# A change to a kernel

A Trainium2 kernel in raw Bass. Each change is traced through the code before it is run; then its result is given, and at the end why.

## The inputs

From the reference program:

~~~python
D_MODEL = 1024
BATCH = 1
SEQ = 2048
DEPTH = 1
CHUNK = 64
Q_BLOCK = 128
N_MEM = 256
EPS = 1e-6
ROPE_THETA = 500000.0
SB_HEADS = 8
SB_HEAD_DIM = D_MODEL // 16
SB_WIDTH = SB_HEADS * SB_HEAD_DIM
DF_HEADS = 4
DF_QK_DIM = D_MODEL // 32
DF_V_DIM = 2 * DF_QK_DIM
DF_WIDTH = DF_HEADS * DF_V_DIM
DF_ROT_DIMS = DF_QK_DIM // 4
MEM_HEADS = 4
MEM_HEAD_DIM = D_MODEL // 16
MEM_WIDTH = MEM_HEADS * MEM_HEAD_DIM
MIX_WIDTH = SB_WIDTH + DF_WIDTH + MEM_WIDTH
PROJ_SIZES = (SB_WIDTH, SB_WIDTH, SB_WIDTH, SB_WIDTH,
              2 * DF_HEADS * DF_QK_DIM, 2 * DF_HEADS * DF_QK_DIM,
              DF_WIDTH, DF_WIDTH,
              MEM_WIDTH, MEM_WIDTH)
PROJ_WIDTH = sum(PROJ_SIZES)
kernel_name = 'hymba_stickbreak_diffattn_memxattn_block'
_drawn_inputs = setup_inputs
def setup_inputs(seed: int = 0) -> dict:
    key = jax.random.key(seed)
    ks = jax.random.split(key, 12)
    f32 = jnp.float32
    x = jax.random.normal(ks[0], (BATCH, SEQ, D_MODEL), f32)
    mem = jax.random.normal(ks[1], (BATCH, N_MEM, D_MODEL), f32)
    offset = jax.random.randint(ks[2], (BATCH, 1), 0, 4096, dtype=jnp.int32)
    positions = (offset + jnp.arange(SEQ, dtype=jnp.int32)[None, :]).astype(jnp.int32)
    w_in = jax.random.normal(ks[3], (DEPTH, D_MODEL, PROJ_WIDTH), f32) * D_MODEL ** -0.5
    w_mem_kv = jax.random.normal(ks[4], (DEPTH, D_MODEL, 2 * MEM_WIDTH), f32) * D_MODEL ** -0.5
    w_out = jax.random.normal(ks[5], (DEPTH, MIX_WIDTH, D_MODEL), f32) * MIX_WIDTH ** -0.5
    g_pre = 1.0 + 0.02 * jax.random.normal(ks[6], (DEPTH, D_MODEL), f32)
    g_post = 1.0 + 0.02 * jax.random.normal(ks[7], (DEPTH, D_MODEL), f32)
    g_mem = 1.0 + 0.02 * jax.random.normal(ks[8], (DEPTH, D_MODEL), f32)
    g_subln = 1.0 + 0.02 * jax.random.normal(ks[9], (DEPTH, DF_V_DIM), f32)
    df_lambda = 0.1 * jax.random.normal(ks[10], (DEPTH, 4, DF_QK_DIM), f32)
    return {'x': x, 'mem': mem, 'positions': positions, 'w_in': w_in, 'w_mem_kv': w_mem_kv,
            'w_out': w_out, 'g_pre': g_pre, 'g_post': g_post, 'g_mem': g_mem,
            'g_subln': g_subln, 'df_lambda': df_lambda}
def setup_inputs(seed=0):
    import zlib
    import numpy as np
    out = dict(_drawn_inputs(seed))
    spreads = {}
    factors = {'g_post': 4.056, 'g_mem': 8.0, 'g_subln': 5.688, 'df_lambda': 4.744}
    for name, (base, spread) in spreads.items():
        noise = np.random.default_rng([zlib.crc32(name.encode()), seed]).standard_normal(out[name].shape)
        drawn = base * np.exp(spread * noise) if base else spread * noise
        out[name] = __import__('jax').numpy.asarray(drawn.astype(out[name].dtype))
    for name, factor in factors.items():
        out[name] = (out[name] * factor).astype(out[name].dtype)
    return out
~~~

## The kernel

This version passes the check below. Parts that the changes do not touch are left out, as marked.

~~~python
from contextlib import ExitStack
import math
import numpy as np
import concourse.bass as bass
from concourse import mybir
F32 = mybir.dt.float32
F32R = mybir.dt.float32r
BF16 = mybir.dt.bfloat16
I32 = mybir.dt.int32
ACT = mybir.ActivationFunctionType
ALU = mybir.AluOpType
AXX = mybir.AxisListType.X
P = 128
D = 1024
S = 2048
DC = D // P
SB = S // P
TQ = 512
NT = S // TQ
NMEM = 256
EPS = 1e-6
HD = 64
SB_H, DF_H, M_H = 8, 4, 4
DQ = 32
V_W = (SB_H + DF_H) * HD
WIDE, NARROW = 256, 128
N_V, N_G = V_W // WIDE, D // WIDE
C_SB = N_V + N_G
# ... lines 29 to 45 stand in the diff
X_SLOT = (-1, -1, 1, 2, 4, 5, 7, 8, 11, 12, 13, 16, 18, 19, 20, 21, 23, 24, 25, 26, 28, 29, 30, 31)
X_AT = {s: [e for e in range(len(X_ITEMS)) if X_SLOT[e] == s] for s in range(-3, 40)}
X_D = [e for e, item in enumerate(X_ITEMS) if item[0] == "d"]
# ... lines 49 to 53 left out
GROUPS = (4, 4, 3, 3, 3)
# ... lines 55 to 61 stand in the diff
def df_units(s):
    h, big, small = df_pair(s)
    return ([(big, first, first, keys, m) for m in range(2) for first, keys in ((0, KEYS), (KEYS, (big + 1) * P - KEYS))]
            + [(small, (big + 1) * P, 0, (small + 1) * P, m) for m in range(2)])
def df_blocks(s, g):
    h, big, small = df_pair(s)
# ... lines 68 to 73 left out
def build(nc, x, mem, positions, w_wide, w_narrow, w_out, g_pre, g_post, g_mem, g_subln,
          df_lambda, const_sq, const_col, out):
    ctx = ExitStack()
    with ctx:
        def sb(name, shape, dt, stack=ctx):
            return stack.enter_context(nc.sbuf_tensor(name, shape, dt))
        def sem(name):
            return ctx.enter_context(nc.semaphore(name))
        def dram(name, shape):
            return nc.dram_tensor(name, shape, F32, kind="Internal").ap()
        v_scr = dram("v_scr", (SB_H + DF_H, S, HD))
        gate_scr = dram("gate_scr", (S, D))
        y_scr = dram("y_scr", (S, D))
# ... lines 87 to 93 stand in the diff
        df_mask_qk = sb("df_mask_qk", [P, P], BF16)
        small = sb("small", [P, 256], F32)
        invf = small[:, 0:1]
        lam = small[:, 1:2]
        qk_scale = sb("qk_scale", [P, 1], F32)
        w_raw = sb("w_raw", [P, DC * WIDE], F32)
        with ExitStack() as a:
            p2 = sb("p2", [P, 2, PAIR], F32, a)
            at = sb("at", [P, 3, TQ], F32, a)
            osb = sb("osb", [P, 2, 4, HD], F32, a)
# ... lines 104 to 111 stand in the diff
        ps = ctx.enter_context(nc.psum_tensor("ps", [P, 8, 512], F32))
        with ExitStack() as first:
            ht_hi = sb("ht_hi", [P, DC, S], F32R, first)
            ht_lo = sb("ht_lo", [P, DC, S], F32R, first)
            with ExitStack() as a:
# ... lines 117 to 133 stand in the diff
                vm = sb("vm", [P, 2, M_H * HD], F32, a)
                with ExitStack() as b:
# ... lines 136 to 160 left out
        def w_lo(cols, dc):
            return w_hl[:, (DC + dc) * cols:(DC + dc + 1) * cols]
        def raw(cols, dc):
# ... lines 164 to 171 stand in the diff
            return psf[:, (j % 3) * KEYS:(j % 3 + 1) * KEYS]
# ... lines 173 to 184 left out
        const_in, const_ok = sem("const_in"), sem("const_ok")
        x_in = [sem(f"x_in{u}") for u in range(4)]
        x_sq, x_var, x_ln, x_y0, x_nr, h_rows = (sem(n) for n in ("x_sq", "x_var", "x_ln", "x_y0", "x_nr", "h_rows"))
        ht_ps, ht_hi_ok, ht_lo_ok = sem("ht_ps"), sem("ht_hi_ok"), sem("ht_lo_ok")
        w_raw_in, w_hi_ok, w_lo_ok, w_free = sem("w_raw_in"), sem("w_hi_ok"), sem("w_lo_ok"), sem("w_free")
        vg_ps, vg_ok, vg_e, vg_ch = sem("vg_ps"), sem("vg_ok"), sem("vg_e"), sem("vg_ch")
# ... lines 191 to 200 stand in the diff
        m_s, m_mx, m_nm, m_p, m_t, m_pt, m_o, m_rc, m_y = (
            sem("m_" + n) for n in ("s", "mx", "nm", "p", "t", "pt", "o", "rc", "y"))
        m_yout = [sem("m_yout0"), sem("m_yout1")]
# ... lines 204 to 213 left out
        pool_go = sem("pool_go")
# ... lines 215 to 217 left out
        o_yg, o_tps, o_thi, o_tlo, o_ps, o_sq, o_ch, o_var, o_ln, o_y0, o_nr, o_n, o_fin = (
            sem("o_" + n) for n in ("yg", "tps", "thi", "tlo", "ps", "sq", "ch", "var", "ln", "y0", "nr", "n", "fin"))
        block = ctx.enter_context(nc.Block())
        y_rows = y_scr.rearrange("(t j p) n -> t p j n", j=4, p=P)
        v_rows = v_scr.rearrange("h (b p) d -> h p b d", p=P)
# ... lines 223 to 229 stand in the diff
            sp.dma_start(gpre_b[:], g_pre.broadcast_to((P, D))).then_inc(const_in, 16)
            sp.dma_start(gsub_b, g_subln.broadcast_to((P, HD))).then_inc(const_in, 16)
            sp.dma_start(lam_in, df_lambda.broadcast_to((P, 4 * DQ))).then_inc(const_in, 16)
# ... lines 233 to 246 left out
            for i in range(1, SB + 7):
                if i + 3 < SB:
                    load_x(i + 3)
                if i == 6:
                    sp.wait_ge(w_lo_ok, DC)
                    sp.dma_start(w_raw[:], w_wide[1]).then_inc(w_raw_in, 16)
# ... lines 253 to 259 stand in the diff
            for c in range(1, N_V):
                sp.wait_ge(w_lo_ok, c * DC + DC)
                sp.dma_start(w_raw[:], w_wide[c + 1]).then_inc(w_raw_in, 16)
# ... lines 263 to 278 left out
            sp.dma_start(rot_scr[0], turns[:]).then_inc(trig_out, 16)
            sp.dma_start(rot_scr[1], trig[:]).then_inc(trig_out, 16)
            store_gates(N_G - 1)
# ... lines 282 to 306 stand in the diff
            sp.dma_start(mem_x, mem[P:2 * P, :]).then_inc(mm_in, 16)
            for c in range(C_MK, C_X + 1):
                sp.wait_ge(w_lo_ok, (c + 1) * DC)
# ... lines 310 to 317 left out
            def store_qk(f):
                _, h, n = X_ITEMS[X_D[f]]
# ... lines 320 to 324 left out
            def load_qk(h):
                u, half = h % 2, S // 2
# ... lines 327 to 408 left out
            for u in range(2):
# ... lines 410 to 416 stand in the diff
                    if dc % 4 == 0 and t >= 2:
# ... lines 418 to 421 left out
            def first_chunk(t):
# ... lines 423 to 426 left out
                dst = ps[:, 4 + b % 4, r * WIDE:(r + 1) * WIDE]
# ... lines 428 to 443 left out
            with pe.Fori(1, N_V + N_G) as c:
                for b in range(8):
                    pe.wait_ge(vg_ok, c * 8 + (b + 1))
                    for r in range(2):
                        s = (2 * b + r) * P
                        dst = ps[:, b, r * WIDE:(r + 1) * WIDE]
                        for dc in range(DC):
# ... lines 451 to 453 left out
                            pe.matmul(dst, ht_hi[:, dc, s:s + P], w_lo(WIDE, dc), start=False, stop=False)
                            mm = pe.matmul(dst, ht_lo[:, dc, s:s + P], w_hi(WIDE, dc), start=False, stop=(dc == DC - 1))
# ... lines 456 to 463 stand in the diff
                    pe.matmul(ps[:, bank, :], w_hi(NARROW, dc), ht_hi[:, dc, cols], start=(dc == 0), stop=False)
                    pe.matmul(ps[:, bank, :], w_hi(NARROW, dc), ht_lo[:, dc, cols], start=False, stop=False)
# ... lines 466 to 537 stand in the diff
                    if dc % 4 == 0 and b == 1:
# ... lines 539 to 542 left out
            for k in range(4):
# ... lines 544 to 546 left out
                for dc in range(DC):
                    pe.wait_ge(w_lo_ok, (C_MK + k) * DC + dc + 1)
                    for b in range(2 if k >= 2 else 1):
                        first, end = dc == 0, dc == DC - 1
                        if k < 2:
                            dst, rows = ps[:, 2 + k, 0:NMEM], slice(0, NMEM)
# ... lines 553 to 729 left out
        def _(act):
            act.preload_act_table_set("natural_log_exp_and_others")
            def split_hi(c, cols, dc, free, whole=False):
                if dc == 0:
                    act.wait_ge(w_raw_in, c * 16 + 16)
                if free is not None:
                    done, value = free
                    if dc < DC - 1 and not whole:
                        act.wait_ge(w_free, c * (DC - 1) + (dc + 1 - (DC - 1)))
                    else:
                        act.wait_ge(done, value)
                nc.scalar.activation(w_hi(cols, dc), raw(cols, dc), ACT.Copy).then_inc(w_hi_ok, 1)
# ... lines 742 to 792 left out
            def gates(c, cols):
                for b in range(8):
# ... lines 795 to 799 left out
                    nc.scalar.activation(ring[:, 2 + b % 2, :], ps[:, b, :], ACT.Exp, scale=-1.0).then_inc(vg_e, 1)
# ... lines 801 to 854 stand in the diff
                    act.wait_ge(mm_ps, 1)
# ... lines 856 to 1020 left out
        def _(dve):
            def split_lo(c, cols, dc):
                dve.wait_ge(w_hi_ok, c * DC + (dc + 1))
                nc.vector.tensor_tensor(w_lo(cols, dc), raw(cols, dc), w_hi(cols, dc).bitcast(F32), ALU.subtract).then_inc(w_lo_ok, 1)
            def newton(var, y0, tmp, y, chain, n):
# ... lines 1026 to 1029 left out
                nc.vector.tensor_scalar(tmp, tmp, -0.5, 1.5, ALU.mult, ALU.add).then_inc(chain, 1)
                dve.wait_ge(chain, n + 3)
# ... lines 1032 to 1040 stand in the diff
            lam4 = lam_in.rearrange("p (a b d) -> p a b d", a=2, b=2)
            prod = ring[:, 0, 0:2 * DQ].rearrange("p (a d) -> p a d", a=2)
            nc.vector.tensor_tensor(prod, lam4[:, :, 0, :], lam4[:, :, 1, :], ALU.mult).then_inc(sb_ch, 1)
# ... lines 1044 to 1104 left out
            def gates(c, cols):
                for b in range(8):
# ... lines 1107 to 1114 left out
                    dve.wait_ge(vg_out[b % 2], 1 + c * 128 + (128 * N_V + 32 * (b // 2)))
                    dve.wait_ge(vg_ch, c * 16 + (2 * b + 2))
                    nc.vector.tensor_tensor(ring[:, b % 2, :], ps[:, b, :], e, ALU.mult).then_inc(vg_ok, 1)
# ... lines 1118 to 1176 stand in the diff
                dve.wait_ge(mm_y0, b + 1)
# ... lines 1178 to 1191 left out
            def x_lo(e):
                _, k, n = X_ITEMS[e]
# ... lines 1194 to 1372 left out
            out_norm(SB - 2, 0, 16 * SB // 2)
# ... lines 1374 to 1386 stand in the diff
                    pool.wait_ge(qk_out[f % 2], 32 * (f // 2))
                pool.sem_inc(pool_go, 1)
                nc.gpsimd.tensor_tensor(lo_tmp[:, f % 2, :], ring[:, X_SUM, :], hi_tmp[:, f % 2, :].bitcast(F32),
                                        ALU.subtract).then_inc(df_lo, 1)
            for s in range(N_SL):
                h, big, small = df_pair(s)
# ... lines 1393 to 1397 left out
def kernel(x, mem, positions, w_in, w_mem_kv, w_out, g_pre, g_post, g_mem, g_subln, df_lambda):
# ... lines 1399 to 1405 left out
    part, at = {}, 0
    for name, n in zip(names, sizes):
        part[name] = w[:, at:at + n]
# ... lines 1409 to 1420 left out
    rot = np.zeros((P, P), np.float32)
    for g in range(0, P, DQ):
        for j in range(4):
            rot[g + 4 + j, g + j] = -1.0
# ... lines 1425 to 1431 stand in the diff
    for g in range(0, P, DQ):
# ... lines 1433 to 1443 left out
    args = [nc.dram_tensor(n, a.shape, mybir.dt.from_np(a.dtype), kind="ExternalInput").ap() for n, a in arrays.items()]
    args.append(nc.dram_tensor("out_y", (S, D), F32, kind="ExternalOutput").ap())
# ... lines 1446 to 1448 left out
~~~

## The check

Each version is built for the chip and then run in the instruction-level simulator with its race detector on. The run must end, and the outputs must be finite and agree with the reference within bounds. A version can fail by a data race, a semaphore race, a deadlock, NaN or inf, wrong values, a read of memory that it has not written, or a refusal by the build. The simulator fills memory that was never written with NaN and refuses most reads of bytes that still belong to an earlier tile.

## Change 1, to the kernel above

~~~diff
--- before.py
+++ after.py
@@ -29,17 +29,40 @@
 C_MK = C_SB + SB_H
 C_X = C_MK + 4
 NEG = -1e30
-Z_MAX = 44.0
 THETA = 500000.0
 LAMBDA_INIT = 0.8 - 0.6 * math.exp(-0.3 * 0)
-SB_STEPS = [(t, kb, max(0, kb - 4 * t)) for t in range(NT) for kb in range(4 * t + 4)]
-N_ST = len(SB_STEPS)
-SB_LAST = {t: max(i for i, s in enumerate(SB_STEPS) if s[0] == t) for t in range(NT)}
-Z_BANK = (0, 1, 2, 3, 6)
-SB_LEAD = 5
-SB_PROJECT = ((0, 2, 5), (0, 3, 14), (1, 0, 28), (1, 1, 36))
-SB_SPLIT = 20
-SB_MULS = [i for i, s in enumerate(SB_STEPS) if s[1] > 0]
+KEYS = 8 * P
+SB_UNITS = [unit for r in range(SB) for unit in
+            ([(r, KEYS, (r + 1) * P - KEYS), (r, 0, KEYS)] if r >= 8 else [(r, 0, (r + 1) * P)])]
+SB_U = len(SB_UNITS)
+SB_N = SB_H * SB_U
+SPLIT_KB = 4
+def sb_unit(i):
+    return (i // SB_U, *SB_UNITS[i % SB_U])
+SB_GROUPS, SB_FIRST = [], []
+for unit in range(SB_N):
+    _, _, first, keys = sb_unit(unit)
+    SB_FIRST.append(len(SB_GROUPS))
+    SB_GROUPS += [(unit, kb, min(4, (first + keys) // P - kb)) for kb in range(first // P, (first + keys) // P, 4)][::-1]
+SB_FIRST.append(len(SB_GROUPS))
+SB_LO = [sum(kb < SPLIT_KB for _, kb, _ in SB_GROUPS[:G]) for G in range(len(SB_GROUPS) + 1)]
+SB_LAST_UNIT = [h * SB_U + max(u for u in range(SB_U) if SB_UNITS[u][0] == 4 * t + 3) for h in range(SB_H) for t in range(NT)]
+N_TILES = SB_H * NT
+def sb_groups(i):
+    return range(SB_FIRST[i], SB_FIRST[i + 1]) if 0 <= i < SB_N else range(0)
+def sb_event(G):
+    return G + sum(last <= SB_GROUPS[G][0] - 2 for last in SB_LAST_UNIT)
+def sb_back(tile):
+    return SB_FIRST[min(SB_N, SB_LAST_UNIT[tile] + 2)] + tile
+SB_EVENTS = {sb_event(G): (False, G) for G in range(len(SB_GROUPS))}
+SB_EVENTS.update({sb_back(tile): (True, tile) for tile in range(N_TILES)})
+SB_PROJECT = {2: (0, 2, 0, 2), 3: (0, 2, 2, 4), 4: (0, 2, 4, 6), 5: (0, 2, 6, 8),
+              7: (0, 3, 0, 1), 8: (0, 3, 1, 3), 10: (0, 3, 3, 5), 12: (0, 3, 5, 7), 13: (0, 3, 7, 8),
+              16: (1, 0, 0, 2), 17: (1, 0, 2, 4), 18: (1, 0, 4, 6), 19: (1, 0, 6, 8),
+              21: (1, 1, 0, 2), 22: (1, 1, 2, 5), 23: (1, 1, 5, 8)}
+SB_STACK = {6: 2, 14: 3, 20: 4, 0: 1}
+SB_SPLIT = {14: (0, 4), 15: (4, 8)}
+V_HI_AT, V_LO_AT = 10, 12
 X_ITEMS = ([("m", 0, n) for n in range(NT)] + [("d", 0, n) for n in range(NT)] + [("m", 1, n) for n in range(NT)]
            + [("d", h, n) for h in (1, 2, 3) for n in range(NT)])
 N_X = len(X_ITEMS) // NT
@@ -55,7 +78,6 @@
 GROUP_AT = tuple(sum(GROUPS[:g]) for g in range(len(GROUPS)))
 N_GR = len(GROUPS)
 PAIR = (SB + 1) * P
-KEYS = 8 * P
 def df_pair(s):
     k = s % (SB // 2)
     return s // (SB // 2), SB - 1 - k, k
@@ -87,7 +109,7 @@
         rot_scr = dram("rot_scr", (2, P, S))
         qk_scr = dram("qk_scr", (DF_H, 2, P, S))
         ident = sb("ident", [P, P], F32)
-        negtri = sb("negtri", [P, P], F32R)
+        twice = sb("twice", [P, HD], F32)
         rotperm = sb("rotperm", [P, P], F32)
         ident_b = sb("ident_b", [P, P], BF16)
         sb_mask = sb("sb_mask", [P, P], BF16)
@@ -104,8 +126,6 @@
             osq = sb("osq", [P, 4, HD], F32, a)
             ots = sb("ots", [HD, TQ], F32, a)
         w_hl = sb("w_hl", [P, 2 * DC * WIDE], F32R)
-        with ExitStack() as a:
-            ring_r = sb("ring_r", [P, 6, TQ], F32R, a)
         ring = sb("ring", [P, 6, TQ], F32)
         v1 = sb("v1", [P, SB, HD + 1], F32)
         acc = sb("acc", [P, 2, 4, HD], F32)
@@ -117,17 +137,19 @@
                 xb = sb("xb", [P, 4, D], F32, a)
                 hb = sb("hb", [P, 3, D], F32, a)
                 gpre_b = sb("gpre_b", [P, D], F32, a)
-                cst = sb("cst", [P, 5, P], F32, a)
+                cst = sb("cst", [P, 4, P], F32, a)
             with ExitStack() as a:
                 ang = sb("ang", [P, S], F32, a)
                 turns = sb("turns", [P, S], F32, a)
                 red = sb("red", [P, S], F32, a)
                 trig = sb("trig", [P, S], F32, a)
             with ExitStack() as a:
-                sb_s = sb("sb_s", [P, S], F32R, a)
-                sb_ma = sb("sb_ma", [P, S], F32R, a)
-                sb_mb = sb("sb_mb", [P, S], F32R, a)
-                sp_hi = sb("sp_hi", [P, 4, TQ], F32R, a)
+                sb_s = sb("sb_s", [P, 5, TQ], F32R, a)
+                sb_ma = sb("sb_ma", [P, 2, TQ], F32R, a)
+                sb_mb = sb("sb_mb", [P, 2, TQ], F32R, a)
+                sb_x = sb("sb_x", [P, 2, KEYS + 1], F32, a)
+                sb_at = sb("sb_at", [P, 2, TQ], F32, a)
+                sb_at_hl = sb("sb_at_hl", [P, 2, TQ], F32R, a)
             with ExitStack() as a:
                 km_hi = sb("km_hi", [P, 2, NMEM], F32R, a)
                 km_lo = sb("km_lo", [P, 2, NMEM], F32R, a)
@@ -164,8 +186,19 @@
             return w_raw[:, dc * cols:(dc + 1) * cols]
         spare = w_hl[:, 2 * DC * NARROW:].rearrange("p (a u n) -> p a u n", a=2, u=2)
         hi_tmp, lo_tmp = spare[:, 0], spare[:, 1]
+        sb_va = w_hl[:, 2 * DC * NARROW:].rearrange("p (u k d) -> p u k d", u=2, k=8)
+        sb_vb = w_raw[:, DC * NARROW:].rearrange("p (k d) -> p k d", k=8)
+        sb_vin = v1[:, 0:SPLIT_KB, 0:HD]
+        sb_ots = v1[:, 8:SB, :].rearrange("p k d -> p (k d)")[:, 0:TQ]
+        nought = small[:, 7:8]
         X_SUM, X_SRC = 4, 5
         psf = ps[:].rearrange("p b n -> p (b n)")
+        def sb_z(i, keys):
+            return psf[:, (i % 2) * KEYS:(i % 2) * KEYS + keys]
+        def sb_beta(i, keys):
+            return ring[:, 2 * (i % 3):2 * (i % 3) + 2, :].rearrange("p a b -> p (a b)")[:, 0:keys]
+        def sb_chunk(h, n):
+            return n if n else 4 * (h % 2)
         def m_col(k, i):
             return small[:, 8 + 8 * k + 2 * (i % 4):10 + 8 * k + 2 * (i % 4)]
         def df_ps(j):
@@ -191,10 +224,10 @@
         vg_out = [sem("vg_out0"), sem("vg_out1")]
         pos_in, trig_ch, trig_val, trig_out = sem("pos_in"), sem("trig_ch"), sem("trig_val"), sem("trig_out")
         sp_ps, sp_act, sp_dve = sem("sp_ps"), sem("sp_act"), sem("sp_dve")
-        sb_z, sb_e, sb_ln, sb_sp, sb_hi, sb_lo, sb_cum, sb_w, sb_o, sb_acc, sb_ch = (
-            sem("sb_" + n) for n in ("z", "e", "ln", "sp", "hi", "lo", "cum", "w", "o", "acc", "ch"))
-        sb_zero = sem("sb_zero")
-        sb_v, sb_yout = [sem("sb_v0"), sem("sb_v1")], [sem("sb_yout0"), sem("sb_yout1")]
+        sb_s_ok, sb_stay, sb_b, sb_one, sb_left, sb_w, sb_t, sb_hi, sb_lo, sb_o, sb_take, sb_acc, sb_ch = (
+            sem("sb_" + n) for n in ("s_ok", "stay", "b", "one", "left", "w", "t", "hi", "lo", "o", "take", "acc", "ch"))
+        sb_zero, sb_vhi, sb_vlo = sem("sb_zero"), sem("sb_vhi"), sem("sb_vlo")
+        sb_v, sb_yout = [sem(f"sb_v{u}") for u in range(3)], [sem("sb_yout0"), sem("sb_yout1")]
         mm_in, mm_sq, mm_ch, mm_ln, mm_y0, mm_h, mm_ps, mm_hi, mm_lo, mm_kv, mm_ka, mm_kd = (
             sem("mm_" + n) for n in ("in", "sq", "ch", "ln", "y0", "h", "ps", "hi", "lo", "kv", "ka", "kd"))
         x_pj, m_qhi, m_qlo = sem("x_pj"), sem("m_qhi"), sem("m_qlo")
@@ -223,7 +256,7 @@
         w_raw_n = w_raw[:, 0:DC * NARROW]
         @block.sync
         def _(sp):
-            for one in (ht_ps, *vg_out, sb_o, sb_acc, *sb_yout):
+            for one in (ht_ps, *vg_out, *sb_yout):
                 sp.sem_inc(one, 1)
             sp.dma_start(cst[:], const_sq.rearrange("c p q -> p c q")).then_inc(const_in, 16)
             sp.dma_start(small[:, 0:1], const_col).then_inc(const_in, 16)
@@ -253,7 +286,7 @@
                 if i == SB + 1:
                     sp.wait_ge(h_rows, SB)
                     sp.wait_ge(ht_ps, 1 + SB)
-                    sp.wait_ge(const_ok, 6)
+                    sp.wait_ge(const_ok, 7)
                     sp.dma_start(red[:].bitcast(I32), positions.broadcast_to((P, S))).then_inc(pos_in, 16)
                 if i >= 7 and i % 2:
                     store_v(0, (i - 7) // 2)
@@ -282,25 +315,32 @@
             for q in range(2):
                 sp.wait_ge(vg_out[q], 1 + 32 * 4 * (N_V + N_G))
             sp.wait_ge(trig_out, 32)
-            def load_v(h, first, end):
-                sp.dma_start(v1[:, first:end, 0:HD], v_rows[h][:, first:end, :]).then_inc(sb_v[first > 0], 16)
-            def stick(h, more):
-                sp.wait_ge(w_lo_ok, h * DC + (C_SB + 1) * DC)
+            def load_v(h):
+                if h >= 2:
+                    sp.wait_ge(sb_o, SB_FIRST[(h - 1) * SB_U])
+                if h:
+                    sp.wait_ge(sb_vlo, h)
+                sp.dma_start(sb_vin, v_rows[h][:, 0:SPLIT_KB, :]).then_inc(sb_v[0], 16)
+                sp.dma_start(sb_va[:, h % 2, SPLIT_KB:8, 0:HD].bitcast(F32), v_rows[h][:, SPLIT_KB:8, :]).then_inc(sb_v[1], 16)
+            def load_v_late(h):
+                if h:
+                    sp.wait_ge(sb_o, SB_FIRST[h * SB_U - 1])
+                sp.dma_start(sb_vb[:, :, 0:HD], v_rows[h][:, 8:SB, :]).then_inc(sb_v[2], 16)
+            sp.wait_ge(sb_zero, 3)
+            load_v(0)
+            load_v_late(0)
+            for h in range(SB_H):
+                sp.wait_ge(w_lo_ok, (h + C_SB + 1) * DC)
                 sp.dma_start(w_raw_n, w_narrow[h + 1]).then_inc(w_raw_in, 16)
+                if h + 1 < SB_H:
+                    load_v(h + 1)
                 for t in range(NT):
-                    if t == NT - 1 and more:
-                        sp.wait_ge(sb_o, h * N_ST + (1 + SB_STEPS.index((NT - 1, 4, 0))))
-                        load_v(h + 1, 0, 4)
-                        sp.wait_ge(sb_o, h * N_ST + (1 + N_ST))
-                        load_v(h + 1, 4, SB)
-                    sp.wait_ge(sb_acc, 1 + h * N_ST + (SB_LAST[t] + 1))
-                    sp.dma_start(y_rows[t][:, :, bass.ts(h, HD)], acc[:, t % 2]).then_inc(sb_yout[t % 2], 16)
-            load_v(0, 0, 4)
-            load_v(0, 4, SB)
-            with sp.Fori(0, SB_H - 1) as h:
-                stick(h, True)
-            stick(SB_H - 1, False)
-            sp.wait_ge(sb_acc, 1 + SB_H * N_ST)
+                    if t == NT - 1 and h + 1 < SB_H:
+                        load_v_late(h + 1)
+                    tile = h * NT + t
+                    sp.wait_ge(sb_acc, tile + 1)
+                    sp.dma_start(y_rows[t][:, :, h * HD:(h + 1) * HD], acc[:, t % 2]).then_inc(sb_yout[t % 2], 16)
+            sp.wait_ge(sb_acc, N_TILES)
             sp.dma_start(mem_g, g_mem.broadcast_to((P, D))).then_inc(mm_in, 16)
             sp.dma_start(mem_x, mem[0:P, :]).then_inc(mm_in, 16)
             sp.wait_ge(mm_h, 1)
@@ -410,7 +450,7 @@
                 sp.wait_ge(o_out[u], 16 * SB // 2)
         @block.tensor
         def _(pe):
-            pe.wait_ge(const_ok, 6)
+            pe.wait_ge(const_ok, 7)
             def transposes(t):
                 pe.wait_ge(h_rows, t + 1)
                 for dc in range(DC):
@@ -456,8 +496,8 @@
                             if b == 7 and r == 1 and dc < DC - 1:
                                 mm.then_inc(w_free, 1)
                     mm.then_inc(vg_ps, 1)
-            def project(c, n, bank, done, part=None):
-                for dc in range(DC) if part is None else range(2 * part, 2 * part + 2):
+            def project(c, n, bank, done, begin=0, end=DC):
+                for dc in range(begin, end):
                     if n == 0:
                         pe.wait_ge(w_lo_ok, c * DC + (dc + 1))
                     cols = slice(n * TQ, (n + 1) * TQ)
@@ -466,72 +506,112 @@
                     mm = pe.matmul(ps[:, bank, :], w_lo(NARROW, dc), ht_hi[:, dc, cols], start=False, stop=(dc == DC - 1))
                     if n == NT - 1 and dc < DC - 1:
                         mm.then_inc(w_free, 1)
-                if part in (None, 3):
+                if end == DC:
                     mm.then_inc(done, 1)
-            def sb_scores(h, i):
-                t, kb, j0 = SB_STEPS[i % N_ST]
-                if kb == 0:
-                    n = i // N_ST * NT + t + 1
-                    pe.wait_ge(sp_act, h * 12 + 3 * n)
-                    pe.wait_ge(sp_dve, h * 8 + 2 * n)
-                if i >= 5:
-                    pe.wait_ge(sb_w, h * N_ST + (i - 4))
-                z = ps[:, Z_BANK[i % 5], j0 * P:TQ]
-                cols = slice(t * TQ + j0 * P, (t + 1) * TQ)
-                diag = kb >= 4 * t
-                pe.matmul(z, sb_s[:, kb * P:(kb + 1) * P], sb_ma[:, cols], start=True, stop=False)
-                mm = pe.matmul(z, sb_s[:, kb * P:(kb + 1) * P], sb_mb[:, cols], start=False, stop=True)
-                if diag:
-                    mm = pe.matmul(ps[:, Z_BANK[i % 5], j0 * P:(j0 + 1) * P], ident_b[:], sb_mask[:], start=False, stop=True,
-                                   skip_group_check=True)
-                mm.then_inc(sb_z, 1)
-            def sb_sums(h, i):
-                j0 = SB_STEPS[i % N_ST][2]
-                pe.wait_ge(sb_lo, h * N_ST + (i + 1))
-                for part in (sp_hi, ring_r):
-                    mm = pe.matmul(ps[:, Z_BANK[i % 5], j0 * P:TQ], negtri[:], part[:, i % 4, j0 * P:TQ], start=False, stop=True,
-                                   skip_group_check=True)
-                mm.then_inc(sb_cum, 1)
-            def sb_values(h, i):
-                t, kb, j0 = SB_STEPS[i % N_ST]
-                if i % N_ST == 0:
-                    pe.wait_ge(sb_v[0], h * 16 + (16 * (i // N_ST) + 16))
-                if i == SB_STEPS.index((1, 4, 0)):
-                    pe.wait_ge(sb_v[1], h * 16 + 16)
-                pe.wait_ge(sb_acc, 1 + h * N_ST + max(0, i - 1))
-                pe.wait_ge(sb_w, h * N_ST + (i + 1))
-                for j in range(j0, 4):
-                    mm = pe.matmul(ps[:, 4 + i % 2, j * (HD + 1):(j + 1) * (HD + 1)], ring[:, 4 + i % 2, j * P:(j + 1) * P],
-                                   v1[:, kb, :], start=True, stop=True)
+            def sb_scores(i):
+                if i >= SB_N:
+                    return
+                h, row, first, keys = sb_unit(i)
+                n = row // 4
+                if row % 4 == 0 and first + keys == (row + 1) * P:
+                    pe.wait_ge(sp_act, 3 * (h * NT + n + 1))
+                    pe.wait_ge(sp_dve, 2 * (h * NT + n + 1))
+                if i >= 2:
+                    pe.wait_ge(sb_b, i - 1)
+                cols = slice(row % 4 * P, (row % 4 + 1) * P)
+                z = sb_z(i, keys)
+                for g in range(-(-keys // TQ)):
+                    w = min(TQ, keys - g * TQ)
+                    kc = sb_chunk(h, first // TQ + g)
+                    pe.matmul(z[:, g * TQ:g * TQ + w], sb_ma[:, n % 2, cols], sb_s[:, kc, 0:w], start=True, stop=False)
+                    mm = pe.matmul(z[:, g * TQ:g * TQ + w], sb_mb[HD:P, n % 2, cols], sb_s[HD:P, kc, 0:w], start=False, stop=True)
+                if first + keys == (row + 1) * P:
+                    mm = pe.matmul(z[:, keys - P:keys], sb_mask[:], ident_b[:], start=False, stop=True, skip_group_check=True)
+                mm.then_inc(sb_s_ok, 1)
+            def bank_free(event):
+                if event >= 2:
+                    back, k = SB_EVENTS[event - 2]
+                    if back:
+                        pe.wait_ge(sb_acc, k + 1)
+                    elif SB_GROUPS[k][1] < SPLIT_KB:
+                        pe.wait_ge(sb_lo, SB_LO[k + 1])
+                    else:
+                        pe.wait_ge(sb_hi, k + 1)
+            def sb_turn(G):
+                i, kb, n = SB_GROUPS[G]
+                _, _, first, keys = sb_unit(i)
+                event = sb_event(G)
+                pe.wait_ge(sb_w, i + 1)
+                bank_free(event)
+                w = sb_beta(i, keys)
+                for b in range(n):
+                    at = kb * P - first + b * P
+                    mm = pe.transpose(ps[:, 4 + event % 2, b * P:(b + 1) * P], w[:, at:at + P], ident[:])
+                mm.then_inc(sb_t, 1)
+            def sb_values(G):
+                i, kb0, blocks = SB_GROUPS[G]
+                h, row, first, keys = sb_unit(i)
+                if row == 0:
+                    pe.wait_ge(sb_vlo, h + 1)
+                if row == SPLIT_KB and kb0 >= SPLIT_KB:
+                    pe.wait_ge(sb_v[1], 16 * (h + 1))
+                if row == 8 and first:
+                    pe.wait_ge(sb_v[2], 16 * (h + 1))
+                if row % 4 == 0 and G == SB_FIRST[i] and first + keys == (row + 1) * P:
+                    pe.wait_ge(sb_take, h * NT + row // 4)
+                pe.wait_ge(sb_hi, G + 1)
+                if kb0 < SPLIT_KB:
+                    pe.wait_ge(sb_lo, SB_LO[G + 1])
+                dst = ps[:, 6, row % 4 * P:(row % 4 + 1) * P]
+                newest = G == SB_FIRST[i] and first + keys == (row + 1) * P
+                oldest = kb0 == 0
+                for b in range(blocks):
+                    kb, cols = kb0 + b, slice(b * P, (b + 1) * P)
+                    begin, end = newest and b == 0, oldest and b == blocks - 1
+                    if kb0 < SPLIT_KB:
+                        v = sb_va[:, h % 2, kb, :]
+                        pe.matmul(dst, v, sb_at_hl[:, 0, cols], start=begin, stop=False)
+                        mm = pe.matmul(dst, v, sb_at_hl[:, 1, cols], start=False, stop=end)
+                    else:
+                        v = sb_va[:, h % 2, kb, :].bitcast(F32) if kb < 8 else sb_vb[:, kb - 8, :]
+                        mm = pe.matmul(dst, v, sb_at[:, G % 2, cols], start=begin, stop=end)
                 mm.then_inc(sb_o, 1)
+            def sb_turn_back(tile):
+                event = sb_back(tile)
+                pe.wait_ge(sb_take, tile + 1)
+                bank_free(event)
+                for j in range(4):
+                    mm = pe.matmul(ps[:, 4 + event % 2, j * HD:(j + 1) * HD], sb_ots[:, j * P:(j + 1) * P], twice[:],
+                                   start=True, stop=True)
+                mm.then_inc(sb_t, 1)
+            def sb_project(i):
+                h, u = divmod(i, SB_U)
+                if u in SB_PROJECT and h < SB_H:
+                    ahead, n, begin, end = SB_PROJECT[u]
+                    if h + ahead < SB_H:
+                        if begin == 0:
+                            pe.wait_ge(sp_act, 3 * ((h + ahead) * NT + n))
+                            pe.wait_ge(sp_dve, 2 * ((h + ahead) * NT + n))
+                        project(C_SB + h + ahead, n, 7, sp_ps, begin, end)
             pe.wait_ge(vg_ok, 8 * (N_V + N_G + 1))
-            def sb_slot(h, i, more):
-                for ahead, n, at in SB_PROJECT:
-                    if at <= i < at + 4 and (more or not ahead):
-                        if i == at:
-                            k = ahead * NT + n
-                            pe.wait_ge(sp_act, h * 12 + 3 * k)
-                            pe.wait_ge(sp_dve, h * 8 + 2 * k)
-                        project(h + (C_SB + ahead), n, 7, sp_ps, i - at)
-                if more or i < N_ST:
-                    sb_scores(h, i)
-                if 3 <= i and (more or i < N_ST + 3):
-                    sb_sums(h, i - 3)
-                if 4 <= i and (more or i < N_ST + 4):
-                    sb_values(h, i - 4)
             for n in range(2):
                 if n:
                     pe.wait_ge(sp_act, 3)
                     pe.wait_ge(sp_dve, 2)
                 project(C_SB, n, 7, sp_ps)
-            pe.wait_ge(sb_zero, 1)
-            for i in range(SB_LEAD):
-                sb_slot(0, i, True)
-            with pe.Fori(0, SB_H - 1) as h:
-                for i in range(SB_LEAD, SB_LEAD + N_ST):
-                    sb_slot(h, i, True)
-            for i in range(SB_LEAD, SB_LEAD + N_ST):
-                sb_slot(SB_H - 1, i, False)
+            pe.wait_ge(sb_zero, 4)
+            for i in range(SB_N + 4):
+                sb_scores(i)
+                for G in sb_groups(i - 3)[-1:]:
+                    sb_values(G)
+                for G in sb_groups(i - 2)[:1]:
+                    sb_turn(G)
+                sb_project(i)
+                for G in sb_groups(i - 2)[1:]:
+                    sb_turn(G)
+                    sb_values(G - 1)
+                if i - 3 in SB_LAST_UNIT:
+                    sb_turn_back(SB_LAST_UNIT.index(i - 3))
             for b in range(2):
                 pe.wait_ge(mm_h, b + 1)
                 for dc in range(DC):
@@ -801,54 +881,72 @@
             with act.Fori(0, N_G - 1) as c:
                 gates(c, WIDE)
             gates(N_G - 1, NARROW)
-            def sb_exp_z(h, i):
-                j0 = SB_STEPS[i % N_ST][2]
-                if i >= 4:
-                    act.wait_ge(sb_cum, h * N_ST + (i - 3))
-                act.wait_ge(sb_z, h * N_ST + (i + 1))
-                nc.scalar.activation(ring[:, i % 4, j0 * P:], ps[:, Z_BANK[i % 5], j0 * P:], ACT.Exp).then_inc(sb_e, 1)
-            def sb_log(h, i):
-                j0 = SB_STEPS[i % N_ST][2]
-                act.wait_ge(sb_e, h * N_ST + (i + 1))
-                nc.scalar.activation(ring[:, i % 4, j0 * P:], ring[:, i % 4, j0 * P:], ACT.Ln, bias=1.0).then_inc(sb_ln, 1)
-            def sb_exp_w(h, i):
-                j0 = SB_STEPS[i % N_ST][2]
-                if i >= 2:
-                    act.wait_ge(sb_o, 1 + h * N_ST + (i - 1))
-                act.wait_ge(sb_cum, h * N_ST + (i + 1))
-                nc.scalar.activation(ring[:, 4 + i % 2, j0 * P:], ps[:, Z_BANK[i % 5], j0 * P:], ACT.Exp).then_inc(sb_w, 1)
-            def sb_stack_hi(h, n, k):
-                cols = slice(n % NT * TQ, (n % NT + 1) * TQ)
-                act.wait_ge(sp_ps, h * NT + (n + 1))
-                dst, src, scale = ((sb_ma[0:HD, cols], ps[0:HD, 7, :], HD ** -0.5), (sb_s[HD:P, cols], ps[HD:P, 7, :], 1.0),
-                                   (sb_ma[HD:P, cols], ps[0:HD, 7, :], HD ** -0.5))[k]
-                nc.scalar.activation(dst, src, ACT.Copy, scale=scale).then_inc(sp_act, 1)
-            def sb_slot(h, i, more):
-                if 1 <= i and (more or i <= N_ST):
-                    sb_log(h, i - 1)
-                if more or i < N_ST:
-                    sb_exp_z(h, i)
-                if 3 <= i and (more or i < N_ST + 3):
-                    sb_exp_w(h, i - 3)
-                for ahead, n, at in SB_PROJECT:
-                    if at + 4 <= i < at + 6 and (more or not ahead):
-                        for k in (0, 1) if i == at + 4 else (2,):
-                            sb_stack_hi(h, ahead * NT + n, k)
-                if SB_SPLIT <= i < SB_SPLIT + DC:
-                    split_hi(h + (C_SB + 1), NARROW, i - SB_SPLIT, (sp_ps, h * NT + NT))
+            def sb_sigmoids(i, part):
+                if i >= SB_N:
+                    return
+                _, row, first, keys = sb_unit(i)
+                if part == 0:
+                    if i >= 2:
+                        act.wait_ge(sb_w, i - 1)
+                        act.wait_ge(sb_left, i)
+                    act.wait_ge(sb_s_ok, i + 1)
+                    nc.scalar.activation(sb_x[:, i % 2, 0:keys], sb_z(i, keys), ACT.Sigmoid, scale=-1.0).then_inc(sb_stay, 1)
+                else:
+                    if i >= 3:
+                        act.wait_ge(sb_t, sb_event(SB_FIRST[i - 2] - 1) + 1)
+                    nc.scalar.activation(sb_beta(i, keys), sb_z(i, keys), ACT.Sigmoid).then_inc(sb_b, 1)
+            def sb_out(G):
+                _, kb, n = SB_GROUPS[G]
+                event = sb_event(G)
+                act.wait_ge(sb_t, event + 1)
+                if kb < SPLIT_KB:
+                    last = max((g for g in range(G) if SB_GROUPS[g][1] < SPLIT_KB), default=-1)
+                else:
+                    last = G - 2
+                if last >= 0:
+                    act.wait_ge(sb_o, last + 1)
+                dst = sb_at_hl[:, 0, 0:n * P] if kb < SPLIT_KB else sb_at[:, G % 2, 0:n * P]
+                nc.scalar.activation(dst, ps[:, 4 + event % 2, 0:n * P], ACT.Copy).then_inc(sb_hi, 1)
+            def sb_take_rows(tile):
+                act.wait_ge(sb_o, SB_FIRST[SB_LAST_UNIT[tile] + 1])
+                if tile:
+                    act.wait_ge(sb_t, sb_back(tile - 1) + 1)
+                nc.scalar.activation(sb_ots, ps[:, 6, :], ACT.Copy).then_inc(sb_take, 1)
+            def sb_stack_hi(k):
+                h, n = divmod(k, NT)
+                act.wait_ge(sp_ps, k + 1)
+                for dst, src, scale in ((sb_ma[0:HD, n % 2, :], ps[0:HD, 7, :], HD ** -0.5),
+                                        (sb_s[HD:P, sb_chunk(h, n), :], ps[HD:P, 7, :], 1.0),
+                                        (sb_ma[HD:P, n % 2, :], ps[0:HD, 7, :], HD ** -0.5)):
+                    nc.scalar.activation(dst, src, ACT.Copy, scale=scale).then_inc(sp_act, 1)
+            def sb_v_hi(h):
+                act.wait_ge(sb_v[0], 16 * (h + 1))
+                nc.scalar.activation(sb_va[:, h % 2, 0:SPLIT_KB, 0:HD], sb_vin, ACT.Copy).then_inc(sb_vhi, 1)
+            act.preload_act_table_set("sigmoid_and_others")
             act.wait_ge(trig_out, 32)
             for q in range(2):
                 act.wait_ge(vg_out[q], 1 + 32 * 4 * (N_V + N_G))
             for n in range(2):
-                for k in range(3):
-                    sb_stack_hi(0, n, k)
-            for i in range(SB_LEAD):
-                sb_slot(0, i, True)
-            with act.Fori(0, SB_H - 1) as h:
-                for i in range(SB_LEAD, SB_LEAD + N_ST):
-                    sb_slot(h, i, True)
-            for i in range(SB_LEAD, SB_LEAD + N_ST):
-                sb_slot(SB_H - 1, i, False)
+                sb_stack_hi(n)
+            sb_v_hi(0)
+            for i in range(SB_N + 4):
+                h, u = divmod(i, SB_U)
+                sb_sigmoids(i, 0)
+                if i - 3 in SB_LAST_UNIT:
+                    sb_take_rows(SB_LAST_UNIT.index(i - 3))
+                for G in sb_groups(i - 2)[:1]:
+                    sb_out(G)
+                sb_sigmoids(i, 1)
+                for G in sb_groups(i - 2)[1:]:
+                    sb_out(G)
+                if u in SB_STACK and h < SB_H and 2 <= h * NT + SB_STACK[u] < N_TILES:
+                    sb_stack_hi(h * NT + SB_STACK[u])
+                if u in SB_SPLIT and h < SB_H:
+                    for dc in range(*SB_SPLIT[u]):
+                        split_hi(C_SB + h + 1, NARROW, dc, (sp_ps, h * NT + NT))
+                if u == V_HI_AT and h + 1 < SB_H:
+                    sb_v_hi(h + 1)
+            act.preload_act_table_set("natural_log_exp_and_others")
             for b in range(2):
                 act.wait_ge(mm_in, 32 + 16 * b)
                 if b:
@@ -1032,9 +1130,11 @@
                 nc.vector.tensor_tensor(y, tmp, y0, ALU.mult).then_inc(chain, 1)
                 dve.wait_ge(chain, n + 4)
             dve.wait_ge(const_in, 80)
-            for k, dst in enumerate((ident, negtri, rotperm, ident_b, sb_mask, df_mask_qk)):
-                src = (0, 1, 2, 0, 3, 4)[k]
+            for k, dst in enumerate((ident, rotperm, ident_b, sb_mask, df_mask_qk)):
+                src = (0, 1, 0, 2, 3)[k]
                 nc.vector.tensor_copy(dst[:], cst[:, src, :]).then_inc(const_ok, 1)
+            for half in (slice(0, HD), slice(HD, P)):
+                nc.vector.tensor_copy(twice[half, :], cst[half, 0, half]).then_inc(const_ok, 1)
             nc.vector.memset(v1[:, :, HD:HD + 1], 1.0).then_inc(lam_ch, 1)
             nc.vector.memset(qk_scale[0:2 * DQ, :], -DQ ** -0.5).then_inc(df_scale, 1)
             nc.vector.memset(qk_scale[2 * DQ:P, :], 1.0).then_inc(df_scale, 1)
@@ -1118,59 +1218,57 @@
             with dve.Fori(0, N_G - 1) as c:
                 gates(c, WIDE)
             gates(N_G - 1, NARROW)
-            def sb_softplus(h, i):
-                j0 = SB_STEPS[i % N_ST][2]
-                dve.wait_ge(sb_ln, h * N_ST + (i + 1))
-                sp_ = ring[:, i % 4, j0 * P:]
-                nc.vector.scalar_tensor_tensor(out=sp_, in0=sp_, scalar=Z_MAX, in1=ps[:, Z_BANK[i % 5], j0 * P:],
-                                               op0=ALU.min, op1=ALU.max).then_inc(sb_sp, 1)
-                dve.wait_ge(sb_sp, h * N_ST + (i + 1))
-                nc.vector.tensor_copy(sp_hi[:, i % 4, j0 * P:], sp_).then_inc(sb_hi, 1)
-            def sb_add(h, i):
-                t, kb, j0 = SB_STEPS[i]
-                o = ps[:, 4 + i % 2, 0:4 * (HD + 1)].rearrange("p (j d) -> p j d", j=4)[:, j0:, :]
-                a = acc[:, t % 2, j0:, :]
-                dve.wait_ge(sb_o, 1 + h * N_ST + (i + 1))
-                if kb == 0:
-                    dve.wait_ge(sb_yout[t % 2], 1 + h * 32 + (16 if t >= 2 else 0))
-                    nc.vector.tensor_copy(a, o[:, :, 0:HD]).then_inc(sb_acc, 1)
-                    return
-                dve.wait_ge(sb_acc, 1 + h * N_ST + i)
-                nc.vector.scalar_tensor_tensor(out=a, in0=o[:, :, HD:HD + 1].broadcast_to((P, 4 - j0, HD)), scalar=-1.0, in1=a,
-                                               op0=ALU.add, op1=ALU.mult).then_inc(sb_ch, 1)
-                dve.wait_ge(sb_ch, h * len(SB_MULS) + (5 + SB_MULS.index(i)))
-                nc.vector.tensor_tensor(a, o[:, :, 0:HD], a, ALU.subtract).then_inc(sb_acc, 1)
-            def sb_stack_lo(h, n, k):
-                cols = slice(n % NT * TQ, (n % NT + 1) * TQ)
-                dve.wait_ge(sp_act, h * 12 + (3 * n + 3))
-                if k == 0:
-                    nc.vector.scalar_tensor_tensor(out=sb_mb[HD:P, cols], in0=ps[0:HD, 7, :], scalar=HD ** -0.5,
-                                                   in1=sb_ma[0:HD, cols].bitcast(F32), op0=ALU.mult, op1=ALU.subtract).then_inc(sp_dve, 1)
-                if k == 1:
-                    nc.vector.tensor_tensor(sb_s[0:HD, cols], ps[HD:P, 7, :], sb_s[HD:P, cols].bitcast(F32),
-                                            ALU.subtract).then_inc(sp_dve, 1)
-            def sb_slot(h, i, more):
-                if i >= 5:
-                    sb_add(h, i - 5)
-                if 1 <= i and (more or i <= N_ST):
-                    sb_softplus(h, i - 1)
-                for ahead, n, at in SB_PROJECT:
-                    if at + 5 <= i < at + 7 and (more or not ahead):
-                        sb_stack_lo(h, ahead * NT + n, i - at - 5)
-                if SB_SPLIT < i <= SB_SPLIT + DC:
-                    split_lo(h + (C_SB + 1), NARROW, i - SB_SPLIT - 1)
+            def sb_scan(i):
+                if i >= SB_N:
+                    return
+                _, row, first, keys = sb_unit(i)
+                dve.wait_ge(sb_stay, i + 1)
+                dve.wait_ge(sb_one, i + 1)
+                newest = first + keys == (row + 1) * P
+                if not newest:
+                    dve.wait_ge(sb_left, i)
+                x = sb_x[:, i % 2, 0:keys + 1][:, ::-1]
+                nc.vector.tensor_tensor_scan(x, x, nought.broadcast_to((P, keys + 1)), 1.0 if newest else sb_x[:, (i - 1) % 2, 0:1],
+                                             ALU.mult, ALU.add).then_inc(sb_left, 1)
+            def sb_rest(G):
+                _, kb, n = SB_GROUPS[G]
+                if kb >= SPLIT_KB:
+                    return
+                dve.wait_ge(sb_hi, G + 1)
+                nc.vector.tensor_tensor(sb_at_hl[:, 1, 0:n * P], ps[:, 4 + sb_event(G) % 2, 0:n * P],
+                                        sb_at_hl[:, 0, 0:n * P].bitcast(F32), ALU.subtract).then_inc(sb_lo, 1)
+            def sb_rows(tile):
+                dve.wait_ge(sb_t, sb_back(tile) + 1)
+                dve.wait_ge(sb_yout[tile % 2], 1 + 16 * (tile // 2))
+                nc.vector.tensor_copy(acc[:, tile % 2], ps[:, 4 + sb_back(tile) % 2, 0:4 * HD].rearrange("p (j d) -> p j d", j=4)
+                                      ).then_inc(sb_acc, 1)
+            def sb_stack_lo(k):
+                h, n = divmod(k, NT)
+                dve.wait_ge(sp_act, 3 * k + 3)
+                nc.vector.scalar_tensor_tensor(out=sb_mb[HD:P, n % 2, :], in0=ps[0:HD, 7, :], scalar=HD ** -0.5,
+                                               in1=sb_ma[0:HD, n % 2, :].bitcast(F32), op0=ALU.mult, op1=ALU.subtract).then_inc(sp_dve, 1)
+                nc.vector.tensor_tensor(sb_s[0:HD, sb_chunk(h, n), :], ps[HD:P, 7, :], sb_s[HD:P, sb_chunk(h, n), :].bitcast(F32),
+                                        ALU.subtract).then_inc(sp_dve, 1)
             dve.wait_ge(trig_out, 32)
-            nc.vector.memset(sb_mb[0:HD, :].bitcast(F32), 0.0).then_inc(sb_zero, 1)
+            for u in range(2):
+                nc.vector.memset(sb_va[:, u, SPLIT_KB:8, HD:P].bitcast(F32), 0.0).then_inc(sb_zero, 1)
+            nc.vector.memset(sb_vb[:, :, HD:P], 0.0).then_inc(sb_zero, 1)
+            nc.vector.memset(nought, 0.0).then_inc(sb_zero, 1)
             for n in range(2):
-                for k in range(2):
-                    sb_stack_lo(0, n, k)
-            for i in range(SB_LEAD):
-                sb_slot(0, i, True)
-            with dve.Fori(0, SB_H - 1) as h:
-                for i in range(SB_LEAD, SB_LEAD + N_ST):
-                    sb_slot(h, i, True)
-            for i in range(SB_LEAD, SB_LEAD + N_ST):
-                sb_slot(SB_H - 1, i, False)
+                sb_stack_lo(n)
+            dve.wait_ge(sb_zero, 4)
+            for i in range(SB_N + 4):
+                h, u = divmod(i, SB_U)
+                sb_scan(i)
+                for G in sb_groups(i - 2):
+                    sb_rest(G)
+                if i - 3 in SB_LAST_UNIT:
+                    sb_rows(SB_LAST_UNIT.index(i - 3))
+                if u in SB_STACK and h < SB_H and 2 <= h * NT + SB_STACK[u] < N_TILES:
+                    sb_stack_lo(h * NT + SB_STACK[u])
+                if u in SB_SPLIT and h < SB_H:
+                    for dc in range(*SB_SPLIT[u]):
+                        split_lo(C_SB + h + 1, NARROW, dc)
             for b in range(2):
                 dve.wait_ge(mm_sq, b + 1)
                 nc.vector.tensor_scalar(col(1, b), col(0, b), 1.0 / D, EPS, ALU.mult, ALU.add).then_inc(mm_ch, 1)
@@ -1374,13 +1472,33 @@
             out_norm(SB - 1, 1, 16 * SB // 2)
         @block.gpsimd
         def _(pool):
-            with pool.Fori(0, SB_H) as h:
-                for i in range(N_ST):
-                    j0 = SB_STEPS[i % N_ST][2]
-                    pool.wait_ge(sb_hi, h * N_ST + (i + 1))
+            def sb_end(i):
+                if i < SB_N:
+                    _, _, _, keys = sb_unit(i)
+                    if i >= 2:
+                        pool.wait_ge(sb_w, i - 1)
                     pool.sem_inc(pool_go, 1)
-                    nc.gpsimd.tensor_tensor(ring_r[:, i % 4, j0 * P:], ring[:, i % 4, j0 * P:],
-                                            sp_hi[:, i % 4, j0 * P:].bitcast(F32), ALU.subtract).then_inc(sb_lo, 1)
+                    nc.gpsimd.memset(sb_x[:, i % 2, keys:keys + 1], 1.0).then_inc(sb_one, 1)
+            def sb_v_lo(h):
+                pool.wait_ge(sb_vhi, h + 1)
+                pool.sem_inc(pool_go, 1)
+                nc.gpsimd.tensor_tensor(sb_va[:, h % 2, 0:SPLIT_KB, HD:P], sb_vin,
+                                        sb_va[:, h % 2, 0:SPLIT_KB, 0:HD].bitcast(F32), ALU.subtract).then_inc(sb_vlo, 1)
+            pool.wait_ge(trig_out, 32)
+            sb_v_lo(0)
+            sb_end(0)
+            sb_end(1)
+            for i in range(SB_N):
+                h, u = divmod(i, SB_U)
+                _, _, _, keys = sb_unit(i)
+                pool.wait_ge(sb_left, i + 1)
+                pool.wait_ge(sb_b, i + 1)
+                b = sb_beta(i, keys)
+                pool.sem_inc(pool_go, 1)
+                nc.gpsimd.tensor_tensor(b, b, sb_x[:, i % 2, 1:keys + 1], ALU.mult).then_inc(sb_w, 1)
+                sb_end(i + 2)
+                if u == V_LO_AT and h + 1 < SB_H:
+                    sb_v_lo(h + 1)
             for f in range(len(X_D)):
                 pool.wait_ge(df_hi, f + 1)
                 if f >= 2:
@@ -1425,7 +1543,7 @@
             rot[g + j, g + 4 + j] = 1.0
     late = (r[:, None] >= 64) & (r[None, :] < 64)
     const_sq = np.stack([
-        np.eye(P), -(r[:, None] >= r[None, :]).astype(np.float32), rot,
+        np.eye(P), rot,
         NEG * (r[:, None] >= r[None, :]), -NEG * late.T]).astype(np.float32)
     inv = np.float32(1.0) / (np.float32(THETA) ** (np.arange(0, 8, 2, dtype=np.float32) / np.float32(8)))
     const_col = np.zeros((P, 1), np.float32)
~~~

### Trace

1. Hunks in order.
- Constants: `SB_UNITS` gives 24 units a head (rows 0-7 one each, rows 8-15 two), so `SB_N`=192. Groups, events and the project/stack/split schedules follow.
- Buffers: `negtri` goes and `twice` comes. `ring_r` goes. `cst` shrinks to 4 matrices. `sb_s`, `sb_ma` and `sb_mb` shrink; `sb_x`, `sb_at` and `sb_at_hl` are new.
- Views: `sb_va` in `w_hl`, `sb_vb` in `w_raw`, `sb_vin` and `sb_ots` in `v1`, `nought` in `small`, and z in banks 0-3.
- Semaphores: a new `sb_*` list, with `sb_v` now three.
- Sync: new value loads and row stores, and `const_ok` 7.
- PE: scores, turns (banks 4/5), values (bank 6), projection (bank 7).
- ACT: sigmoids, copies, stacking. DVE: scan, low parts, rows. Pool: end column, value low part, product. Host: constants.

2. Space. The old overlay was bounded by xb+hb+gpre_b+cst = 16384+12288+4096+2560 = 35328 bytes. The new one is about 10240+4096+4096+8200+4096+4096 = 34824 bytes, or 34816 with the smaller `cst`. `twice` takes 256 bytes where `negtri` took 512. The total does not grow.

3. Constants. `cst` is eye, rot, mask, late. `src = (0, 1, 0, 2, 3)` matches the destinations. Five copies plus two halves of `twice` give 7. Both halves are identity blocks, so `twice` adds partitions 0-63 to 64-127.

4. Views. `w_hl` holds 4096 elements and its upper 2048 are 2·8·128. `w_raw`'s upper 1024 are 8·128. Narrow weights stay in the lower halves. `sb_ots` takes 512 of 520 elements of v1 blocks 8-15 and wipes their ones columns; the stick-breaking code no longer reads these. Later readers of v1 are in lines left out.

5. Scores. `sb_ma` is q_hi twice, `sb_s` is k_lo over k_hi, and `sb_mb[HD:P]` is q_lo: the three wanted products. `sb_mb[0:HD]` is no longer read, so its lost memset is harmless. Operands swap to give [q, key]; `sb_mask` as lhsT transposes to match. Bank pair i%2 is reused after `pe.wait_ge(sb_b, i - 1)`, which covers both sigmoids of unit i-2, since ACT is FIFO.

6. Is the key chunk overwritten early? Head 1's n=1 is projected in units 21-23 of head 0 and stacked at i=24 into chunk 1. `act.wait_ge(sp_ps, k + 1)` with k=5 needs the last projection, issued after scores(23); matmuls complete in order. Chunk 0/4 alternates by head. n=2 stacks at u=6, after rows 0-3 have used `sb_ma` slot 0. These overwrites are ordered.

7. Scan. The reversed x starts at x[keys]=1, so x[k+1] ends as the product of later stays, and the product with beta is correct. The second unit takes x[0] of slot (i-1)%2, protected by `dve.wait_ge(sb_left, i)`. ACT overwrites that slot only after `sb_left` ≥ i and `sb_w` ≥ i-1. Pool's memset touches column keys ≥ 128, never column 0. `nought` is set before `dve.wait_ge(sb_zero, 4)`.

8. Ring slot i%3: the write of unit i waits `sb_t` for the last group of unit i-3, whose transposes PE issues at trip i-1. First trips i=0,1,2 need no wait. No cycle appears here.

9. Events. Tile 0's last unit is 3; `sb_back(0)` = SB_FIRST[5]+0, and groups of unit 5 onward gain one. PE issues the turn back at i=6 after unit 4's turns, matching. The last tile has unit 191, `SB_FIRST[192]`+31, at i=194 < 196. `bank_free` waits on the second reader, `sb_lo`, for low groups and on `sb_hi` for others.

10. Values. `sb_at_hl` is rewritten after `sb_o` of the previous low group, `sb_at` after G-2; PE has issued both by then. Bank 6 starts a new row only after the preceding row's groups, and a new tile waits `sb_take`. At i=6 ACT's take stands before unit 4's copies, so PE's wait for `sb_take` ≥ 1 can be met.

11. Value loads on `sb_v[0]`. `load_v(1)` waits `sb_vlo` ≥ 1. Pool reached that through `sb_vhi`, which ACT set after `act.wait_ge(sb_v[0], 16 * (h + 1))`. The first DMA was therefore fully counted before the second is issued. `sb_v[2]` is likewise covered: `load_v_late(1)` waits `sb_o` ≥ SB_FIRST[23], past PE's wait on `sb_v[2]` ≥ 16.

12. And `sb_v[1]`? `load_v(0)` issues a DMA with `.then_inc(sb_v[1], 16)`. The only printed consumer is `pe.wait_ge(sb_v[1], 16 * (h + 1))` at row 4. Sync's h=0 trip then waits `w_lo_ok` ≥ 64, which concerns weights only, starts the weight DMA, and enters `load_v(1)`. Since 1 is not ≥ 2 there is no `sb_o` wait; `sb_vlo` ≥ 1 depends on `sb_v[0]` alone. So the second DMA on `sb_v[1]` can be issued while the first is unfinished and before PE has passed ≥ 16.

13. Does queue order save it? The Trainium skill's DMA page says completion is not FIFO per issuing engine, and that two DMAs in flight on one semaphore can satisfy the earlier wait with mixed increments. PE's ≥ 16 could then be met by parts of both loads, with head 0's blocks 4-7 incomplete. The two destinations differ (slots 0 and 1), so the slot alternation does not order the counts.

14. A middle trip, h=3: `load_v(4)` waits `sb_o` ≥ SB_FIRST[72], meaning heads 0-2 are done. That proves `sb_v[1]` ≥ 48, while head 3's load needs 64. `sb_vlo` ≥ 4 again proves only the vin load. PE awaits ≥ 64 only at row 4 of head 3.

15. Remaining places. Sync's stores alternate `sb_yout`, and DVE waits 1+16·(tile//2), closing reuse. Split at u=14,15 follows the end of n=3 at u=13; `w_free` gets 7 per column block. Sync's weight load for a head follows the previous head's last store, around u=2, in time for u=14. No deadlock is found. Sigmoid of ±1e30 is 0 or 1, finite.

16. Weighing. Arithmetic, slots and bank reuse close. The one open place is the shared `sb_v[1]`: two loads not separated by any wait on the first, against a wait for the lower count. In practice the first load has time to land, so values would probably be right, but the race detector judges ordering. The forecast is a semaphore race.

Verdict before the run: it fails with a semaphore race (chance of passing: 36 in 100).

### Result

The version failed with a semaphore race.

~~~text
SemaphoreRace: PE (I-2081) waits for semaphore $149 sb_v1 >= 16, which can be met by SP (I-330) (incremented it to 16) and also by SP (I-336) (incremented it to 32): on hardware the wait may pass after either.
~~~

## Trying a fix

Step 12 found it: SP's I-330 and I-336 are likely `load_v(0)` and `load_v(1)`, both raising `sb_v1` towards PE's >= 16 at I-2081. A repair must order the later DMA; waiting in `load_v` for the earlier full count covers every head.

~~~diff
--- before.py
+++ after.py
@@ -321,4 +321,5 @@
                 if h:
                     sp.wait_ge(sb_vlo, h)
+                    sp.wait_ge(sb_v[1], 16 * h)
                 sp.dma_start(sb_vin, v_rows[h][:, 0:SPLIT_KB, :]).then_inc(sb_v[0], 16)
                 sp.dma_start(sb_va[:, h % 2, SPLIT_KB:8, 0:HD].bitcast(F32), v_rows[h][:, SPLIT_KB:8, :]).then_inc(sb_v[1], 16)
~~~

Before head h's load, `sb_v[1]` must have reached 16 * h, so its increment follows those that PE's wait counts. The awaited DMA is already issued and depends on nothing later, so no deadlock arises; no space or count changes. `sb_v[0]` and `sb_v[2]` are already ordered by `sb_vlo` and `sb_o`. The remaining risk is a fault hidden behind this one, such as a left-out reader of the ones columns of `v1`. Chance of passing: 77 in 100.

The patched version passed the check.

The patched version passed, which confirms that ordering the `sb_v[1]` loads cures the fault; it was not run on a chip. Nothing of the change is undone. What goes is the overlap of two consecutive loads on `sb_v[1]`. The wait also stands before the `sb_vin` load, which `sb_vlo` already orders, so that load is held too. The try's "must" is too strong. Separate semaphores for the two slots of `sb_va` would also serve, because for h >= 2 `load_v(h)` waits on `sb_o` for all of head h - 2, past PE's wait on that slot's load.

## Why change 1 failed

The message gives the rule: a wait must not be one that either of two unordered increments can meet. In the printed code only `load_v` raises `sb_v[1]`, so the counts 16 and 32 name the loads of heads 0 and 1. Before the change, `load_v(h + 1, 4, SB)` waited on `sb_o` for the whole of head h, past PE's wait.

On a chip the fault is real though probably rare: the DMA page says two DMAs in flight on one semaphore can fill the count before the first has landed.

The trace in hindsight. The forecast was right. Steps 12 and 13 decided it, and both hold. Step 14's counts hold when recounted: for h=4 the wait is SB_FIRST[72], heads 0-2 done, and PE awaits 64 for head 3; the message names only the loads of heads 0 and 1. Step 11's claim for `sb_v[2]` also holds, since the last group of unit 22 follows row 8's wait. Two side remarks are false, and the forecast rests on neither. Step 1 says `sb_s` shrinks, while it grows from 2048 to 5·512 = 2560 elements a partition, the 10240 bytes that step 2 counts. Step 4 says `sb_ots` wipes the ones columns of blocks 8-15, while block 15's is element 519, past the 512 taken. Step 7 gives ACT's waits in the overwriting unit's own index: the slot that the scan of unit i reads is overwritten by unit i + 1, so the counts are `sb_left` >= i + 1 and `sb_w` >= i, and they cover that scan. Step 4 leaves later readers of v1 to lines left out; step 15's closing of `w_free` rests partly on unprinted code. The failing result does not settle those doubts, but the patched version keeps the same lines and passed the check.

To carry over. When successive DMA loads raise one semaphore, as in a prefetch of the next head's data, check that each load that an earlier wait does not count is issued only after that wait has passed, or after the full count that it awaits has been reached. Alternate loads may have their own semaphores instead, with the same check on each. A wait on the semaphore of a sibling DMA that is issued before the load, as on `sb_v[0]` here, does not order the load.
